# A change to a kernel

A Trainium2 kernel in raw Bass. Each change is traced through the code before it is run; then its result is given, and at the end why.

## The inputs

From the reference program:

~~~python
D_MODEL = 1024
BATCH = 1
SEQ = 512
DEPTH = 1
CHUNK = 64
MAX_STREAM_CHUNKS = 64
POOL_WINDOWS = (2, 4, 8, 16)
POOL_GROUPS = len(POOL_WINDOWS)
D_POOL = D_MODEL // 2
POOL_GW = D_POOL // POOL_GROUPS
D_CONV = D_MODEL // 2
CONV_WIDTH = 31
N_HEADS = 8
QK_NOPE = 64
QK_ROPE = 32
V_HEAD = 64
Q_LORA = 384
KV_LORA = 256
ROPE_THETA = 10000.0
Q_BLOCK = 128
N_BRANCH = 3
OFF_CONV = D_POOL
OFF_Q = OFF_CONV + 2 * D_CONV
OFF_KV = OFF_Q + Q_LORA
OFF_KR = OFF_KV + KV_LORA
OFF_GATE = OFF_KR + QK_ROPE
D_IN = OFF_GATE + N_BRANCH * D_MODEL
IN_SPLITS = (OFF_CONV, OFF_Q, OFF_KV, OFF_KR, OFF_GATE)
N_EXPERTS = 16
N_GROUPS = 4
EXPERTS_PER_GROUP = N_EXPERTS // N_GROUPS
TOPK_GROUPS = 1
TOP_K = 2
D_EXPERT = 512
MOE_BLOCK = 128
D_PLE = 256
DEEPNORM_ALPHA = (2 * DEPTH) ** 0.25
DEEPNORM_BETA = (8 * DEPTH) ** -0.25
LN_EPS = 1e-5
RMS_EPS = 1e-6
DEPTH_2 = 2
N_EVEN = (DEPTH_2 + 1) // 2
N_ODD = DEPTH_2 // 2
ALPHA = (2 * DEPTH_2) ** 0.25
BETA = (8 * DEPTH_2) ** -0.25
def setup_inputs(seed=0):
    out = dict(first_inputs(seed))
    for name, value in second_inputs(seed + 1).items():
        if name != "x":
            out[name + "_2"] = value
    return out
def setup_inputs(seed=0):
    import zlib
    import numpy as np
    out = dict(_drawn_inputs(seed))
    spreads = {}
    factors = {'conv_ln_b': 3.173,
     'q_norm_g': 5.097,
     'kv_norm_g': 4.255,
     'ssm_conv_b_2': 8.0,
     'ssm_d_2': 3.714,
     'ssm_norm_g_2': 8.0,
     'ffn_conv_b_2': 8.0}
    for name, (base, spread) in spreads.items():
        noise = np.random.default_rng([zlib.crc32(name.encode()), seed]).standard_normal(out[name].shape)
        drawn = base * np.exp(spread * noise) if base else spread * noise
        out[name] = jnp.asarray(drawn.astype(out[name].dtype))
    for name, factor in factors.items():
        out[name] = (out[name] * factor).astype(out[name].dtype)
    return out
~~~

## The kernel

This version passes the check below. Parts that the changes do not touch are left out, as marked.

~~~python
from contextlib import ExitStack
import numpy as np
import concourse.bass as bass
from concourse import mybir
F32 = mybir.dt.float32
I32 = mybir.dt.int32
ALU = mybir.AluOpType
ACT = mybir.ActivationFunctionType
AX = mybir.AxisListType
P = 128
S = 512
D = 1024
C8 = D // P
NT = S // P
NS = 4
SLAB = 8
# ... lines 17 to 20 left out
EXPERTS, FE, TOPK = 16, 512, 2
NEEDED = EXPERTS + (TOPK * S - EXPERTS) // P
NB = (NEEDED + 1) // 2 * 2 + 2
MORE_ROUNDS = (NB - 4) // 2
LEAST = (TOPK * S // P + 1) // 2 * 2
ALPHA1 = 2.0 ** 0.25
ALPHA2 = 4.0 ** 0.25
SSM_H, SSM_P, SSM_N = 16, 64, 128
FOX_H = 16
FF = 2816
FT = FF // P
NEG = -1e30
# ... lines 33 to 43 stand in the diff
def starts(rows, k):
    out, at = {}, 0
    for row in rows:
        out[row[0]] = at
        at += row[k]
    return out, at
SLAB0, NSLABS = starts(STAGES, 1)
T0, _ = starts(STAGES, 2)
A0, _ = starts(AUX, 1)
# ... lines 53 to 58 left out
       ("lnf1_g", 8), ("lnf1_b", 8), ("dt_bias", 1), ("a_log", 1), ("b_f", 1), ("router_bias", 16),
       ("router", 128), ("w_dt", 128), ("w_f", 128), ("pool_w", 512)]
PAR0, NPAR = starts(PAR, 1)
CST = [("ident", 128), ("ones", 128), ("mean_p", 128), ("mean_d", 128), ("mask_fox", 128), ("mask_mla", 128), ("mask_ssd", 128), ("invcnt", 64),
       ("before", 128), ("iota", NB), ("tokens", 4),
       ("invfreq", 1), ("sign", 1), ("ln_eps", 1), ("rms_eps", 1), ("zero", 1), ("one", 1), ("halfpi", 1)]
# ... lines 65 to 70 stand in the diff
           DTV=29712, DTE=30224, ACS=30736, TK=31248)
FFN = dict(G=0, PAD=11264, T=13320, SUMS=24576, E=28672)
FOX = dict(QH=0, KH=8192, V=16384, O=20480, PTS=24576, QB=25856, VB=26880, F=27392)
ARENA = 32800
class Count:
    def __init__(self, sem):
        self.sem, self.n, self.i, self.per = sem, 0, None, 0
    def inc(self, ins):
        ins.then_inc(self.sem, 1)
        self.n += 1
    def now(self, back=0):
        return self.n - back if self.i is None else self.i * self.per + (self.n - self.first * self.per - back)
    def enter(self, i, per, first=0):
        self.i, self.per, self.base, self.first = i, per, self.n, first
# ... lines 85 to 87 left out
def lin(i, per, base):
    return base if i is None else i * per + base
def one(ap):
    return ap.rearrange("p o n -> p (o n)")
def build(nc, w_stream, x, p, positions, par, cst, sel16, x_tok, slot_tok, y_slots, out):
    with ExitStack() as ctx:
        def sb(name, cols, dt=F32):
            return ctx.enter_context(nc.sbuf_tensor(name, [P, cols], dt))
        def sem(name):
            return ctx.enter_context(nc.semaphore(name))
        ring = sb("ring", NS * SLAB * P)
        Xt, Rt, SQt = sb("X", C8 * S), sb("R", C8 * S), sb("SQ", C8 * S)
        X, R, SQ = (t[:, :].rearrange("p (c s) -> p c s", s=S) for t in (Xt, Rt, SQt))
        part = sb("part", NPAR)
        cstt = sb("cstt", NCST)
        STD, RSTD = sb("STD", S), sb("RSTD", S)
        stat = sb("stat", 64)
        arena = sb("arena", ARENA)
# ... lines 106 to 111 stand in the diff
        squares_added = sem("squares_added")
        constants_loaded, x_loaded = sem("constants_loaded"), [sem(f"x_loaded{h}") for h in range(2)]
        loaded, p_loaded, sel_loaded = sem("loaded"), sem("p_loaded"), sem("sel_loaded")
        dve_step, act_step = sem("dve_step"), sem("act_step")
        ln_centred, ln_rstd, ln_scaled = sem("ln_centred"), sem("ln_rstd"), sem("ln_scaled")
        ln_squared, ln_done = sem("ln_squared"), sem("ln_done")
        r_centred, r_squared, r_sums, r_mean2, r_var, r_std, r_scaled, x_done = (
            sem(n) for n in ("r_centred", "r_squared", "r_sums", "r_mean2", "r_var", "r_std", "r_scaled", "x_done"))
        conv_in, pads_zero, pool_mixed, rope_q, k_rope, k_rope_in = (
            sem("conv_in"), sem("pads_zero"), sem("pool_mixed"), sem("rope_q"), sem("k_rope"), sem("k_rope_in"))
        att_q, att_v, att_masked, att_max, att_nm, att_rs, att_prob = (
            sem(n) for n in ("att_q", "att_v", "att_masked", "att_max", "att_nm", "att_rs", "att_prob"))
        merged, resid = sem("merged"), sem("resid")
        routed, xtok_sent, slots_known, experts_known, ints, table_zero, table_set, table_read = (
            sem(n) for n in ("routed", "xtok_sent", "slots_known", "experts_known", "ints", "table_zero", "table_set",
                             "table_read"))
        tok_sum, y_filled = sem("tok_sum"), sem("y_filled")
        xg_loaded, yo_sent = [sem(f"xg_loaded{n}") for n in range(2)], [sem(f"yo_sent{n}") for n in range(2)]
        yg_loaded = [sem(f"yg_loaded{n}") for n in range(2 * NT)]
        sc_in, sc_y, xbc_conv, xbc_done, dt_e, dt_ln, a_neg, dt_ready = (
            sem(n) for n in ("sc_in", "sc_y", "xbc_conv", "xbc_done", "dt_e", "dt_ln", "a_neg", "dt_ready"))
        ssd_dx, ssd_prev, ssd_l, ssd_e, ssd_m, ssd_d, ssd_u, dte = (
            sem(n) for n in ("ssd_dx", "ssd_prev", "ssd_l", "ssd_e", "ssd_m", "ssd_d", "ssd_u", "dte"))
        ffn_conv, ffn_g, ffn_silu = sem("ffn_conv"), sem("ffn_g"), sem("ffn_silu")
        st_prod, st_copy, st_sum, st_out, st_weights, st_inputs = (
            sem(n) for n in ("st_prod", "st_copy", "st_sum", "st_out", "st_weights", "st_inputs"))
        f_e, f_ln, f_cum, f_rows, f_ones = (sem(n) for n in ("f_e", "f_ln", "f_cum", "f_rows", "f_ones"))
        out_done = sem("out_done")
# ... lines 140 to 147 left out
        def ar(at, n, w=S, rows=slice(0, P)):
            return arena[rows, at:at + n * w].rearrange("p (c s) -> p c s", s=w)
        ident, ones, mean_p, mean_d = cm("ident"), cm("ones"), cm("mean_p"), cm("mean_d")
        _m, _o, _s, _x, _f = MIX, MOE, SSM, FOX, FFN
# ... lines 152 to 155 left out
        CQ, CKV, KT = ar(_m["CQ"], 3), ar(_m["CKV"], 2), ar(_m["KT"], 2)
# ... lines 157 to 159 left out
        XG, XST, YO = ar(_o["XG"], 2, D), ar(_o["XST"], 2 * C8, P), ar(_o["YO"], 2, D)
        SGB, ACTB, ACTT = (arena[:, _o[n]:_o[n] + S] for n in ("SGB", "ACTB", "ACTT"))
        PG, XTK, YG, MT = ar(_o["PG"], 8), ar(_o["XTK"], 4, D), ar(_o["YG"], 2 * NT, D), ar(_o["MT"], 4, D)
        PLE = ar(_o["PLE"], 2)
        SEL, AFF, CMP, RANK, KEEP, GSC, WTOK = (
            arena[:, _o["SEL"] + a:_o["SEL"] + b] for a, b in
            ((0, 128), (128, 256), (256, 512), (512, 576), (576, 640), (640, 656), (656, 720)))
        DEST, DTMP, CNT, BEND, BSTART, BCMP, BEXP = (
            arena[:, _o["SEL"] + a:_o["SEL"] + b] for a, b in
            ((720, 784), (784, 848), (848, 912), (912, 928), (928, 944), (944, 944 + 16 * NB),
             (944 + 16 * NB, 944 + 17 * NB)))
        RTMP = arena[:, _o["SEL"] + 944 + 17 * NB:_o["SEL"] + 944 + 17 * NB + MORE_ROUNDS]
        RCNT = arena[:, _o["SEL"] + 960 + 17 * NB:_o["SEL"] + 961 + 17 * NB]
        MISC = _o["SEL"] + 961 + 17 * NB
        DMM, DWT, KIN = arena[:, MISC:MISC + 8], arena[:, MISC + 8:MISC + 16], arena[:, MISC + 16:MISC + 80]
        DI, TOKI, BEI, ROUNDS, IDX, ZI = (
# ... lines 176 to 197 stand in the diff
        DTB = ar(_s["DT"], 6)
        DT, DTE, ACS, TK = (arena[:, _s[n]:_s[n] + S] for n in ("DTV", "DTE", "ACS", "TK"))
        IN1, IN2, XA = R[:, 0:2], R[:, 2:4], R[:, 4:8]
        CHP, XP = ar(_s["T"], 2, 514), ar(_s["T"] + 1028, 4, 515)
        FIRST = ar(_s["DT"], 4)
        EB, LB, MB, CSB = R[:, 0:2], R[:, 2:4], R[:, 4:6], R[:, 6:8]
        G, FP, TF = ar(_f["G"], FT), ar(_f["PAD"], 4, 514), ar(_f["T"], 4)
        H = S // 2
        SUMS = {stage: arena[:, at:at + 4096].rearrange("p (b q n) -> p b q n", b=2, q=4)
                for stage, at in (("s_in", _s["SUMS"]), ("up0", _f["SUMS"]), ("up1", _f["SUMS"]))}
        PROD = {stage: arena[:, at:at + H] for stage, at in (("s_in", _s["CB"]), ("up0", _f["E"]), ("up1", _f["E"]))}
        TS = SQt[:, :].rearrange("p (q k s) -> p q k s", q=4, k=4)
        XE = Xt[:, :].rearrange("p (k o s) -> p k o s", o=2, s=S)
        PLAIN = {"s_in": 0, "up0": 2, "up1": 2}
# ... lines 212 to 220 left out
        def st_at(kind, stage, p, n, i=None):
            per, each = dict(prod=(7, 2), copy=(3, 0), sum=(2, 0), out=(3, 2), weights=(1, 0))[kind]
            plain = PLAIN[stage]
            base = ST[stage][kind] + each * plain + per * (p - plain) + n
# ... lines 225 to 227 left out
        def pair_block(slab, q, k):
            at = ((slab + q // 2) % NS) * SLAB * P + (4 * (q % 2) + k) * P
# ... lines 230 to 244 left out
        NORMS = {}
        total = dict(centred=0, n=0, scaled=0, squared=0)
        def norm(name, c, src, dst, g, b, eps, fn=ACT.Identity, sq=SQ):
            last = {"ln2": A0["mout"]}.get(name, 0) + C8 - 1
            index = sum(m["summed"] for m in NORMS.values()) + 1
# ... lines 250 to 266 left out
        HALF = (slice(0, H), slice(H, S))
# ... lines 268 to 278 left out
        def norm_done(name, k=None):
            return NORMS[name]["scaled"] + (NORMS[name]["c"] if k is None else k + 1)
        def conv_gate_tile(m):
            return T0["branch"] + 32 + (m if m < 2 else 2 * m)
        def conv_proj_tile(m):
            return T0["branch"] + 32 + (2 + m if m < 2 else 2 * m + 1)
        block = ctx.enter_context(nc.Block())
        def m_ready(eng, t, i=None, per=0):
            eng.wait_ge(m_full, lin(i, per, t + 1))
        def a_ready(eng, t, i=None, per=0):
            eng.wait_ge(a_full, lin(i, per, t + 1))
        def m_read(eng, t, i=None, per=0):
# ... lines 291 to 296 stand in the diff
            return bank[4 + t % 4]
        @block.sync
        def _(sp):
            sp.dma_start(cstt[:, :], cst).then_inc(constants_loaded, 16)
            for h in range(2):
                sp.dma_start(X[:, 4 * h:4 * h + 4], x[h * S:(h + 1) * S].rearrange("(c p) s -> p c s", p=P))\
                    .then_inc(x_loaded[h], 16)
            sp.dma_start(part[:, :], par).then_inc(loaded, 16)
            sp.dma_start(KR.bitcast(I32), positions).then_inc(loaded, 16)
            def load(slab, row, i=None, per=0):
                if slab >= NS:
                    sp.wait_ge(slab_used, lin(i, per, slab - NS + 1))
                src = w_stream[row] if isinstance(row, int) else w_stream[bass.ds(row, 1)].rearrange("o p n -> p (o n)")
                sp.dma_start(ring[:, (slab % NS) * SLAB * P:(slab % NS + 1) * SLAB * P], src)\
                    .then_inc(slab_full[slab % NS], 16)
            def run(first, last, back):
                rounds = (last - first) // NS
                with sp.Fori(0, rounds) as i:
                    for slab in range(first, first + NS):
                        load(slab, i * NS + (slab - back), i, NS)
                for slab in range(first + rounds * NS, last):
                    load(slab, slab - back)
# ... lines 319 to 346 stand in the diff
                    sp.dma_start(out[k * P:(k + 1) * P, HALF[h]], X[:, k, HALF[h]]).then_inc(out_done, 16)
            sp.wait_ge(out_done, 2 * 16 * C8)
        @block.tensor
        def _(pe):
            st = dict(n=0, b=0, pending=False)
            def weights(width=1, i=None, per=0):
                if st["b"] == 0:
                    slab = st["n"]
                    pe.wait_ge(slab_full[slab % NS], lin(i, 16 * per // NS, 16 * (slab // NS + 1)))
                    st["pending"] = slab > 0
                at = ((st["n"] % NS) * SLAB + st["b"]) * P
                st["b"] += width
                if st["b"] == SLAB:
                    st["b"], st["n"] = 0, st["n"] + 1
                return ring[:, at:at + width * P]
            def signal(ins, final=None):
                if final is not None:
                    ins.then_inc(final, 1)
                elif st["pending"]:
                    ins.then_inc(slab_used, 1)
                    st["pending"] = False
            def tile(t, rhs, i=None, per_t=0, per_s=0, norm=None, ready=None, width=S, within=None):
                if t >= 4:
                    m_read(pe, t - 4, i, per_t)
                for k, r in enumerate(rhs):
# ... lines 372 to 376 left out
                    mm = pe.matmul(mbank(t)[:, 0:width], w, r, start=(k == 0), stop=(k == len(rhs) - 1))
# ... lines 378 to 380 left out
            def loop(rounds, tiles, slabs, body):
                n0 = st["n"]
# ... lines 383 to 386 left out
            def stats(name, waits=(), between=None):
# ... lines 388 to 391 left out
                if n["ln"]:
# ... lines 393 to 395 left out
                    for k, v in enumerate(src):
# ... lines 397 to 400 left out
                        mm = pe.matmul(abank(t)[:, :], ones, v, start=(k == 0), stop=(k == len(src) - 1))
# ... lines 402 to 408 left out
                for k in range(c):
# ... lines 410 to 413 left out
                    mm = pe.matmul(abank(t)[:, :], ones, n["sq"][:, k], start=(k == 0), stop=(k == c - 1))
# ... lines 415 to 445 left out
            def four_by_halves(t0, name, first, second):
                n0 = st["n"]
                for h in range(2):
                    for j in range(4):
                        t, slab = t0 + j, n0 + j
# ... lines 451 to 453 left out
                        for k in range(C8):
                            if j == 0:
                                pe.wait_ge(*done(name, h, k))
                            at = ((slab % NS) * SLAB + k) * P
                            mm = pe.matmul(mbank(t)[:, HALF[h]], ring[:, at:at + P], X[:, k, HALF[h]],
# ... lines 459 to 468 left out
            def attention(name):
# ... lines 470 to 481 left out
                def values(h, i=None):
# ... lines 483 to 485 left out
                    for n, blocks in enumerate((((0, 0), (1, 0), (2, 0), (3, 0)), ((1, 1), (2, 1), (3, 1)),
                                                ((2, 2), (3, 2), (3, 3)))):
                        a_read(pe, t + n - 4, i, per)
                        for m, (q, k) in enumerate(blocks):
                            tr = pe.transpose(abank(t + n)[:, m * P:(m + 1) * P],
# ... lines 491 to 494 left out
                    for k, at in enumerate((0, 512, 896, 1152)):
                        if k < 3:
                            a_read(pe, t + k, i, per)
                        mm = pe.matmul(abank(t + 3)[0:64, k * P:S], a["VB"][:, 4 * (h % 2) + k, :],
# ... lines 499 to 525 left out
            for k in range(2):
                w = weights(4)
                for t in range(NT):
                    mm = pe.matmul(mbank(T0["uv"] + t)[:, :], CKV[:, k, t * P:(t + 1) * P], w,
# ... lines 530 to 541 left out
            def branch(i):
# ... lines 543 to 559 left out
            def route(q):
# ... lines 561 to 563 left out
                for k in range(C8):
                    if q in (0, 2):
                        pe.wait_ge(*done("ln1", q // 2, k))
                    mm = pe.matmul(abank(t)[:, 16 * q:16 * q + 16], X[:, k, q * P:(q + 1) * P],
# ... lines 568 to 570 left out
            def x_by_token():
                for q in range(NT):
                    for half in range(2):
                        t = A0["xtok1"] + 2 * q + half
                        a_read(pe, t - 4)
                        for j in range(4):
                            tr = pe.transpose(abank(t)[:, j * P:(j + 1) * P], X[:, 4 * half + j, q * P:(q + 1) * P],
                                              ident)
                        tr.then_inc(a_full, 1)
# ... lines 580 to 588 left out
            for m in range(4, C8):
                tile(T0["pg"] + m, Xr)
                if m == 5:
                    t = A0["count"]
                    pe.wait_ge(routed, 1)
                    a_read(pe, t - 4)
                    for q in range(NT):
                        for r in range(q + 1):
                            pe.matmul(abank(t)[:, 16 * q:16 * q + 16], cm("before") if r == q else ones,
                                      KIN[:, 16 * r:16 * r + 16], start=(r == 0), stop=(r == q))
                    for r in range(NT):
# ... lines 600 to 642 stand in the diff
            up(0, 1)
# ... lines 644 to 660 stand in the diff
            for k in range(C8):
                t = A0["mout"] + k
                a_read(pe, t - 4)
                for q in range(NT):
                    pe.wait_ge(tok_sum, q + 1)
                    tr = pe.transpose(abank(t)[:, q * P:(q + 1) * P], MT[:, q, k * P:(k + 1) * P], ident)
                tr.then_inc(a_full, 1)
            stats("ln2", [(resid, 1)])
            t = A0["dt"]
            a_read(pe, t - 4)
            for k in range(C8):
                pe.wait_ge(ln_done, norm_done("ln2", k))
                mm = pe.matmul(abank(t)[0:16, :], pmat("w_dt", k, 16), X[:, k], start=(k == 0), stop=(k == C8 - 1))
            mm.then_inc(a_full, 1)
            def seven_products(stage, norm):
                n0, plain, t0 = st["n"], PLAIN[stage], ST[stage]["inputs"]
# ... lines 677 to 683 left out
                def eight_products():
                    for h in range(2):
                        for n in range(4):
                            slab = n0 + 2 * (n // 2)
# ... lines 688 to 692 left out
                            for k in range(C8):
# ... lines 694 to 696 left out
                                mm = pe.matmul(st_bank(stage, n)[:, HALF[h]], pair_block(slab, q, k // 2),
# ... lines 698 to 704 left out
                def pair(p, i, first=False):
                    slab = n0 + 2 * p
                    def total(q, k):
                        return SUMS[stage][:, p % 2, q, k * P:(k + 1) * P]
                    def product(out, w, v, start, used=0, normed=False, between=None):
                        for k in range(4):
# ... lines 711 to 714 left out
                            mm = pe.matmul(out, w(k), v(k), start=start and k == 0, stop=k == 3,
# ... lines 716 to 755 left out
            def sout_first(n):
# ... lines 757 to 761 left out
                for k in range(C8):
                    mm = pe.matmul(mbank(t)[:, :], weights(1), YY[:, k], start=(k == 0), stop=(n < 4 and k == C8 - 1))
                    signal(mm, m_full if n < 4 and k == C8 - 1 else None)
            def sout_more(m, g):
                t = T0["sout"] + 4 + m
                for k in range(4):
                    w = weights(1)
                    pe.wait_ge(ln_done, norm_done(f"grms{g}", k))
                    mm = pe.matmul(mbank(t)[:, :], w, YY[:, 8 + 4 * g + k], start=False, stop=(g == 1 and k == 3))
# ... lines 771 to 774 left out
            for n, src in enumerate((ACS, DT, DTE)):
                for c in range(NT):
                    tr = pe.transpose(abank(t)[:, 64 * n + 16 * c:64 * n + 16 * c + 16],
# ... lines 778 to 781 left out
            for g in range(2):
                t = A0["btok"] + g
                a_read(pe, t - 4)
                for c in range(NT):
                    tr = pe.transpose(abank(t)[:, c * P:(c + 1) * P], XBC[:, 8 + g, c * P:(c + 1) * P], ident)
                tr.then_inc(a_full, 1)
            for c in range(NT):
                for g in range(2):
                    t = A0["xtok"] + 2 * c + g
                    a_read(pe, t - 4)
                    for j in range(4):
                        tr = pe.transpose(abank(t)[:, j * P:(j + 1) * P], XBC[:, 4 * g + j, c * P:(c + 1) * P], ident)
                    tr.then_inc(a_full, 1)
            for g in range(2):
                t = A0["cb"] + g
                a_read(pe, t - 4)
                for c in range(NT):
                    cs = slice(c * P, (c + 1) * P)
                    mm = pe.matmul(abank(t)[:, cs], XBC[:, 8 + g, cs], XBC[:, 10 + g, cs], start=True, stop=True)
# ... lines 801 to 821 left out
            for j in range(C8):
# ... lines 823 to 833 left out
                for c in range(NT):
                    cs = slice(c * P, (c + 1) * P)
                    for h in (2 * j, 2 * j + 1):
                        r = slice(64 * (h % 2), 64 * (h % 2) + 64)
                        mm = pe.matmul(abank(t)[r, cs], XDT[:, c, h * 64:h * 64 + 64], MB[:, h % 2, cs],
                                       start=True, stop=(c == 0))
                    for h in (2 * j, 2 * j + 1):
                        r = slice(64 * (h % 2), 64 * (h % 2) + 64)
                        f = slice((h % 8) * 64, (h % 8) * 64 + 64)
                        if c:
                            mm = pe.matmul(abank(t)[r, cs], SQ[:, 2 * (c - 1) + h // 8, f], CSB[:, h % 2, cs],
# ... lines 845 to 889 left out
        def _(act):
# ... lines 891 to 1034 left out
            with act.Fori(0, 2) as i:
                for m in range(C8):
# ... lines 1037 to 1039 left out
                    act.activation(MSG[:, m % 2], mbank(t)[:, :], ACT.Sigmoid,
                                   bias=part[:, bass.ds(i * 8 + (PAR0["b_gate"] + m), 1)]).then_inc(m_out[t % 4], 1)
            def conv_gate(m):
                t = conv_gate_tile(m)
                m_read(act, conv_proj_tile(m - 2) if m >= 2 else T0["branch"] + 29 + 2 * m)
                m_ready(act, t)
                act.activation(MSG[:, m % 2], mbank(t)[:, :], ACT.Sigmoid, bias=pc("b_gate", 16 + m))\
                    .then_inc(m_out[t % 4], 1)
# ... lines 1048 to 1053 left out
            act.activation(AFF[:, 0:64], abank(t)[:, 0:64], ACT.Sigmoid).then_inc(a_out[t % 4], 1)
            for q in range(NT):
                for half in range(2):
                    t = A0["xtok1"] + 2 * q + half
                    a_ready(act, t)
                    act.activation(XTK[:, q, half * S:(half + 1) * S], abank(t)[:, :], ACT.Copy)\
                        .then_inc(a_out[t % 4], 1)
            for n in range(4, 8):
                a_read(act, A0["xtok1"] + n)
            act.dma_start(x_tok.rearrange("(q p) d -> p q d", p=P), XTK).then_inc(xtok_sent, 16)
            for m in range(C8):
                t = T0["pg"] + m
                m_ready(act, t)
# ... lines 1067 to 1089 stand in the diff
            silu(1)
            finish(0)
            silu(2)
            finish(1)
            silu(3)
            finish(2)
            rounds = rounds_to_run(act)
            with act.Fori(0, rounds) as i:
                silu(4, i)
# ... lines 1099 to 1108 stand in the diff
                a_ready(act, t)
                act.activation(b[0:16, 0], abank(t)[0:16, :], ACT.Identity, bias=pc(bias, 0, slice(0, 16)))\
                    .then_inc(a_out[t % 4], 1)
            def log1p_exp(b, n):
                act.wait_ge(dt_ln, 2 * n + 1)
# ... lines 1114 to 1117 left out
            def to_ends():
                act.wait_ge(dte, 1)
                for c in range(NT):
                    last = ACS[0:16, (c + 1) * P - 1:(c + 1) * P]
# ... lines 1122 to 1124 left out
            def copies(stage, p, i=None):
                a, e, b, c = (st_bank(stage, n)[:, 0:H] for n in range(4))
                act.wait_ge(st_prod, st_at("prod", stage, p, 1, i))
                act.activation(b, a, ACT.Copy).then_inc(st_copy, 1)
                act.wait_ge(st_prod, st_at("prod", stage, p, 2, i))
                act.activation(PROD[stage], e, ACT.Copy).then_inc(st_copy, 1)
                act.wait_ge(st_prod, st_at("prod", stage, p, 3, i))
                act.activation(c, b, ACT.Copy).then_inc(st_copy, 1)
# ... lines 1133 to 1266 left out
        def _(dve):
# ... lines 1268 to 1270 left out
            def norm_dve(name):
                n = NORMS[name]
                t = A0[name]
                if n["ln"]:
                    a_ready(dve, t)
                    for k in range(n["c"]):
                        ins = dve.scalar_tensor_tensor(out=n["src"][:, k], in0=abank(t)[:, :],
# ... lines 1278 to 1337 left out
            def add_up(k):
                if k:
                    sync()
                    ins = dve.tensor_tensor(SQ[:, 0], R[:, 0] if k == 1 else SQ[:, 0], R[:, k], ALU.add)
# ... lines 1342 to 1372 left out
            def residual_norm(name):
# ... lines 1374 to 1378 left out
                def shift(m):
                    if name == "lnm0" and m >= 4:
                        ins = dve.tensor_tensor(base(m), base(m), abank(t0)[:, :], ALU.subtract)
                    else:
                        ins = dve.scalar_tensor_tensor(out=base(m), in0=base(m), scalar=alpha, in1=abank(t0)[:, :],
# ... lines 1384 to 1400 left out
                def add_square(m, h):
# ... lines 1402 to 1404 left out
                    ins = dve.tensor_tensor(SUMSQ[:, cs], SUMSQ[:, cs], square_of(m)[:, cs], ALU.add)
# ... lines 1406 to 1416 left out
                def centre(h):
                    t, cs = t0 + 1 + 2 * h, HALF[h]
                    for k in range(C8):
                        ins = dve.tensor_tensor(R[:, k, cs], R[:, k, cs], abank(t)[:, 0:H], ALU.subtract)
# ... lines 1421 to 1659 left out
            for q in range(NT):
                c = slice(16 * q, 16 * q + 16)
                ins = dve.scalar_tensor_tensor(out=DEST[:, c], in0=BSTART, scalar=float(P), in1=abank(t)[:, c],
# ... lines 1663 to 1665 left out
            ins.then_inc(a_out[t % 4], 1)
            sync()
            a_read(dve, t)
            dve.tensor_scalar(BEI, BEXP, float(EXPERTS - 1), None, ALU.min).then_inc(experts_known, 1)
# ... lines 1670 to 1681 left out
                    step.inc(dve.scalar_tensor_tensor(out=CMP[:, 64 * n + 16 * q:64 * n + 16 * q + 16], in0=DEST[:, c],
                                                      scalar=DMM[:, 4 * n + q:4 * n + q + 1], in1=WTOK[:, c],
                                                      op0=ALU.is_equal, op1=ALU.mult))
            sync()
            step.inc(dve.tensor_reduce(DWT, CMP[:, 0:128].rearrange("p (q e) -> p q e", e=16), AX.X, ALU.add))
# ... lines 1687 to 1710 stand in the diff
                half_out(b - 1, i)
            x_evacuate(0)
            x_evacuate(1)
            product(0)
            block_of_slots(1)
            block_of_slots(2)
            block_of_slots(3)
            rounds = rounds_to_run(dve)
# ... lines 1719 to 1727 stand in the diff
                m_ready(dve, t)
                dve.tensor_tensor(PG[:, m], PG[:, m], mbank(t)[:, :], ALU.mult).then_inc(m_out[t % 4], 1)
                m_read(dve, t)
                step.inc(dve.scalar_tensor_tensor(out=R[:, m], in0=X[:, m], scalar=ALPHA1, in1=PG[:, m],
                                                  op0=ALU.mult, op1=ALU.add))
            def token_outputs(q):
                for n in range(2):
                    dve.wait_ge(yg_loaded[2 * q + n], 16)
                    y, w = YG[:, 2 * q + n], DWT[:, 4 * n + q:4 * n + q + 1]
                    if n == 0:
                        step.inc(dve.tensor_scalar(MT[:, q], y, w, None, ALU.mult))
# ... lines 1739 to 1748 left out
            for k in range(C8):
# ... lines 1750 to 1753 left out
                dve.tensor_tensor(R[:, k], R[:, k], abank(t)[:, :], ALU.add).then_inc(a_out[t % 4], 1)
# ... lines 1755 to 1840 left out
            for q in range(6):
                shared_sums("s_in", 12 + q, XP[:, 2 * (q % 2) + 1, 3 + H:3 + S])
                tiles_ready("s_in", 12 + q)
                for t in (2 * q, 2 * q + 1):
# ... lines 1845 to 1848 left out
                    for j in (2, 1, 0):
                        sync()
                        ins = dve.scalar_tensor_tensor(out=XA[:, t % 4], in0=XP[:, t % 4, j:j + S],
# ... lines 1852 to 1996 left out
        def _(pool):
            def attention(name):
                a = ATT[name]
                def copies(h, i=None):
# ... lines 2001 to 2004 left out
                    pool.wait_ge(att_q, lin(i, 2, a["h0"] + h + 1))
                    if h >= 2 or i is not None:
                        pool.wait_ge(a_full, lin(i, 8, A0[name] + 4 * (h - 2) + 4))
                    at = h * 64 if i is None else None
                    v = a["V"][:, :, at:at + 64] if i is None else a["V"][:, :, bass.ds(i * 128 + h * 64, 64)]
                    pool.tensor_copy(a["VB"][:, 4 * (h % 2):4 * (h % 2) + 4, :], v).then_inc(att_v, 1)
                    pool.wait_ge(att_v, lin(i, 2, a["h0"] + h + 1))
# ... lines 2012 to 2028 left out
            for n in range(2 * NT):
                pool.indirect_dma_start(slot_tok, bass.IndirectOffsetOnAxis(ap=DI[:, n:n + 1], axis=0),
                                        TOKI[:, n % NT:n % NT + 1], None).then_inc(table_set, 16)
            pool.wait_ge(table_set, 16 * 2 * NT)
            pool.dma_start(IDX, slot_tok.rearrange("(b p) o -> p (b o)", p=P), allow_slow_non_contiguous=True)\
# ... lines 2034 to 2049 stand in the diff
                    pool.indirect_dma_start(YG[:, g], None, y_slots.rearrange("b p d -> (b p) d"),
                                            bass.IndirectOffsetOnAxis(ap=DI[:, 4 * n + q:4 * n + q + 1], axis=0))\
                        .then_inc(yg_loaded[g], 16)
            pool.wait_ge(a_full, A0["ln2"])
            pool.dma_start(SEL16[0:16, :], sel16).then_inc(sel_loaded, 16)
            pool.wait_ge(xbc_done, 12)
            for h in range(SSM_H):
                pool.wait_ge(ssd_u, h + 1)
                if h >= 2:
                    a_ready(pool, pair_tile(h // 2 - 1))
# ... lines 2060 to 2083 left out
def _stream(a):
# ... lines 2085 to 2116 left out
    for at in (0, 4 * D, 3 * D):
# ... lines 2118 to 2127 left out
    def ffn(i):
        up = a["ffn_w_up_2"][i]
        r = []
        for m in range(FT):
            r += _pair(up, m * P, FF + m * P)
        return r + _last_again(_tiles(a["ffn_w_down_2"][i]))
    b += ffn(0)
# ... lines 2135 to 2141 stand in the diff
        out[n // SLAB, :, n % SLAB] = x
    return out.reshape(rows, P, SLAB * P)
def _params(a):
    part = np.zeros((P, NPAR), np.float32)
    def put(name, v):
        part[:v.shape[0], PAR0[name]:PAR0[name] + v.shape[1]] = v
# ... lines 2148 to 2173 left out
    def rows(w):
# ... lines 2175 to 2227 left out
~~~

## The check

Each version is built for the chip and then run in the instruction-level simulator with its race detector on. The run must end, and the outputs must be finite and agree with the reference within bounds. A version can fail by a data race, a semaphore race, a deadlock, NaN or inf, wrong values, a read of memory that it has not written, or a refusal by the build. The simulator fills memory that was never written with NaN and refuses most reads of bytes that still belong to an earlier tile.

## Change 1, to the kernel above

~~~diff
--- before.py
+++ after.py
@@ -33,11 +33,11 @@
 TWO_PI = 2.0 * np.pi
 MAGIC = 1.5 * 2.0 ** 23
 STAGES = [("in", 19, 19), ("uq", 3, 8), ("uk", 1, 4), ("uv", 1, 4), ("att", 0, 4 * HEADS1),
-          ("branch", 36, 48), ("wout", 12, 12), ("pg", 8, 8), ("moe", 12 * NB, 4 * NB), ("pp", 2, 8),
+          ("branch", 36, 48), ("wout", 12, 12), ("pg", 8, 8), ("pp", 2, 8),
           ("s_in", 44, 0), ("sout", 20, 16), ("up0", 44, 0), ("down0", 33, 12), ("fqk", 16, 16), ("fv", 8, 8),
           ("fatt", 0, 4 * FOX_H), ("fout", 12, 12), ("up1", 44, 0), ("down1", 33, 12)]
 AUX = [("ln_in", 2), ("qrms", 1), ("kvrms", 1), ("poolw", 4), ("att", 4 * HEADS1), ("convln", 2), ("ln1", 5),
-       ("route", 1), ("xtok1", 8), ("count", 1), ("moe", 4 * NB + 3), ("mout", 8), ("ln2", 2),
+       ("route", 1), ("xtok1", 8), ("count", 1), ("mout", 8), ("ln2", 2),
        ("dt", 1), ("acst", 1), ("btok", 2), ("xtok", 8), ("cb", 2),
        ("state", 6), ("head", 25), ("grms1", 1), ("lnm0", 5), ("lnf0", 5), ("f", 1),
        ("fatt", 4 * FOX_H), ("lnm1", 5), ("lnf1", 5)]
@@ -65,6 +65,7 @@
 CST0, NCST = starts(CST, 1)
 MIX = dict(ZB=0, ZP=6144, UP=8320, PW=10432, CQ=11488, CKV=13024, KT=14048, KR=15072, COS=15584,
            SIN=16096, QH=16608, KH=20704, V=24800, RT=26848, QB=27872, VB=28896, PTS=29408, SG=30688, MG=16608)
+ES = 12
 MOE = dict(XG=0, XST=2048, YO=4096, SGB=6144, ACTB=6656, ACTT=7168, PG=7680, XTK=11776, SEL=15872, MT=17920,
            YG=22016, PLE=31712)
 SSM = dict(ZS=0, XBC=4096, Y=10240, SUMS=14336, T=18432, BT=18432, XDT=19456, ONE=23568, CB=25616, DT=26640,
@@ -106,6 +107,10 @@
         bank = [ctx.enter_context(nc.psum_tensor(f"bank{i}", [P, S], F32)) for i in range(8)]
         slab_full = [sem(f"slab_full{i}") for i in range(NS)]
         slab_used = sem("slab_used")
+        e_full, e_used = [sem(f"e_full{i}") for i in range(ES)], sem("e_used")
+        e_mfull, e_afull, x_index, pool_waited = (
+            sem(n) for n in ("e_mfull", "e_afull", "x_index", "pool_waited"))
+        e_mout, e_aout = [sem(f"e_mout{i}") for i in range(4)], [sem(f"e_aout{i}") for i in range(4)]
         m_full, a_full = sem("m_full"), sem("a_full")
         m_out = [sem(f"m_out{i}") for i in range(4)]
         a_out = [sem(f"a_out{i}") for i in range(4)]
@@ -176,22 +181,24 @@
             arena[:, MISC + a:MISC + b].bitcast(I32) for a, b in
             ((80, 88), (88, 92), (92, 92 + NB), (92 + NB, 93 + NB), (93 + NB, 94 + 2 * NB),
              (94 + 2 * NB, 95 + 3 * NB)))
+        LAST = 3
         def gate_tile(b):
-            return T0["moe"] + (4 * b - 2 if b else 0)
-        def down_tile(b):
-            return T0["moe"] + (4 * b + 4 if b < NB - 1 else 4 * NB - 2)
+            return 4 * b - 2 if b else 0
+        def down_tile(b, last=False):
+            return 4 * b + (2 if last else 4)
         def xt_tile(b):
-            return A0["moe"] + (4 * b - 1 if b >= 2 else 3 * b)
+            return 4 * b - 1 if b >= 2 else 3 * b
         def actt_tile(b):
-            return A0["moe"] + 4 * b + 6
+            return 4 * b + 6
+        def up_slab(b):
+            return 12 * b - 4 if b else 0
+        def down_slab(b, last=False):
+            return 12 * b + (8 if last else 16)
+        ERING = arena[:, _o["MT"]:_o["MT"] + ES * SLAB * P]
+        XIDX = arena[:, MISC + 95 + 3 * NB:MISC + 97 + 3 * NB].bitcast(I32)
         def rounds_to_run(eng):
             eng.wait_ge(experts_known, 1)
             return eng.value_load(ROUNDS[0:1, 0:1], min_val=(LEAST - 4) // 2, max_val=MORE_ROUNDS - 1)
-        def count_skipped(eng, rounds, counts):
-            with eng.Fori(rounds, MORE_ROUNDS) as i:
-                for s, each, base in counts:
-                    eng.wait_ge(s, i * each + base)
-                    eng.sem_inc(s, each)
         ZS, XBC, BT, CBS = ar(_s["ZS"], 8), ar(_s["XBC"], 12), ar(_s["BT"], 2), ar(_s["CB"], 2)
         XDT, DX, SEL16 = ar(_s["XDT"], 4, 1024), R[:, 0:6], arena[:, _s["ONE"]:_s["ONE"] + 2048]
         YY = ar(_s["Y"], 16)
@@ -291,6 +298,14 @@
             eng.wait_ge(m_out[t % 4], lin(i, per // 4, t // 4 + 1))
         def a_read(eng, t, i=None, per=0):
             eng.wait_ge(a_out[t % 4], lin(i, per // 4, t // 4 + 1))
+        def em_ready(eng, t, i=None):
+            eng.wait_ge(e_mfull, lin(i, 8, t + 1))
+        def ea_ready(eng, t, i=None):
+            eng.wait_ge(e_afull, lin(i, 8, t + 1))
+        def em_read(eng, t, i=None):
+            eng.wait_ge(e_mout[t % 4], lin(i, 2, t // 4 + 1))
+        def ea_read(eng, t, i=None):
+            eng.wait_ge(e_aout[t % 4], lin(i, 2, t // 4 + 1))
         def mbank(t):
             return bank[t % 4]
         def abank(t):
@@ -319,28 +334,34 @@
             for slab in range(NS):
                 load(slab, slab)
             sp.dma_start(PLE, p.rearrange("(c p) s -> p c s", p=P)).then_inc(p_loaded, 16)
-            m0 = SLAB0["moe"]
+            m0 = SLAB0["pp"]
             run(NS, m0, 0)
             def expert(b, i=None, k=0):
                 col = BEI[0:1, b:b + 1] if i is None else BEI[0:1, bass.ds(i * 2 + k, 1)]
                 return sp.value_load(col, min_val=0, max_val=EXPERTS - 1)
-            def loads(b, e, part_, at, i=None):
-                for j in range(8 if part_ == "up" else 4):
-                    row = e * 12 + (m0 + j + (0 if part_ == "up" else 8))
-                    load(m0 + at + j, row, i, 24)
+            def loads(e, slab0, n, row0, i=None):
+                for j in range(n):
+                    slab = slab0 + j
+                    if slab >= ES:
+                        sp.wait_ge(e_used, lin(i, 24, slab - ES + 1))
+                    row = e * 12 + (m0 + row0 + j)
+                    sp.dma_start(ERING[:, (slab % ES) * SLAB * P:(slab % ES + 1) * SLAB * P],
+                                 w_stream[bass.ds(row, 1)].rearrange("o p n -> p (o n)"))\
+                        .then_inc(e_full[slab % ES], 16)
             rounds = rounds_to_run(sp)
-            loads(0, expert(0), "up", 0)
+            loads(expert(0), up_slab(0), 8, 0)
             for b in (1, 2, 3):
-                loads(b, expert(b), "up", 12 * b - 4)
-                loads(b - 1, expert(b - 1), "down", 12 * b + 4)
+                loads(expert(b), up_slab(b), 8, 0)
+                loads(expert(b - 1), down_slab(b - 1), 4, 8)
+            back = -12 * EXPERTS
+            for slab in range(m0, m0 + NS):
+                load(slab, slab - back)
             with sp.Fori(0, rounds) as i:
                 for b in (4, 5):
-                    loads(b, expert(b, i, b), "up", 12 * b - 4, i)
-                    loads(b - 1, expert(b - 1, i, b - 1), "down", 12 * b + 4, i)
-            before = m0 + 44
-            count_skipped(sp, rounds, [(slab_full[n], 6 * 16, 16 * ((before - n + NS - 1) // NS)) for n in range(NS)])
-            loads(NB - 1, expert(3, rounds, 3), "down", 12 * NB - 4)
-            run(SLAB0["pp"], NSLABS, 12 * (NB - EXPERTS))
+                    loads(expert(b, i, b), up_slab(b), 8, 0, i)
+                    loads(expert(b - 1, i, b - 1), down_slab(b - 1), 4, 8, i)
+            loads(expert(LAST, rounds, LAST), down_slab(LAST, True), 4, 8, rounds)
+            run(m0 + NS, NSLABS, back)
             for h in range(2):
                 for k in range(C8):
                     sp.wait_ge(*done("lnf1", h, k))
@@ -600,43 +621,56 @@
                         mm = pe.matmul(abank(t)[:, 64:80], ones, KIN[:, 16 * r:16 * r + 16],
                                        start=(r == 0), stop=(r == NT - 1))
                     mm.then_inc(a_full, 1)
-            def wide(t, lhs, i=None):
-                m_read(pe, t - 4, i, 8)
+            def wide(t, lhs, slab0, i=None):
+                if t >= 4:
+                    em_read(pe, t - 4, i)
                 for k, w_ in enumerate(lhs):
-                    w = weights(4, i, 24)
-                    mm = pe.matmul(mbank(t)[:, :], w_, w, start=(k == 0), stop=(k == len(lhs) - 1))
-                    signal(mm, m_full if k == len(lhs) - 1 else None)
+                    slab = slab0 + k // 2
+                    if k % 2 == 0:
+                        pe.wait_ge(e_full[slab % ES], lin(i, 32, 16 * (slab // ES + 1)))
+                    at = (slab % ES) * SLAB * P + (k % 2) * S
+                    mm = pe.matmul(bank[t % 4][:, :], w_, ERING[:, at:at + S], start=(k == 0), stop=(k == len(lhs) - 1))
+                    if k % 2 == 0 and slab > 0:
+                        mm.then_inc(e_used, 1)
+                mm.then_inc(e_mfull, 1)
             def x_transposes(b, i=None):
                 pe.wait_ge(xg_loaded[b % 2], lin(i, 16, 16 * (b // 2 + 1)))
                 for n in range(3):
                     t = xt_tile(b) + n
-                    a_read(pe, t - 4, i, 8)
+                    if t >= 4:
+                        ea_read(pe, t - 4, i)
                     for j in range(3 * n, min(3 * n + 3, C8)):
                         tr = pe.transpose(abank(t)[:, (j - 3 * n) * P:(j - 3 * n + 1) * P],
                                           XG[:, b % 2, j * P:(j + 1) * P], ident)
-                    tr.then_inc(a_full, 1)
+                    tr.then_inc(e_afull, 1)
             def act_transposes(b, i=None):
                 t = actt_tile(b)
-                m_read(pe, gate_tile(b) + 1, i, 8)
-                a_read(pe, t - 4, i, 8)
+                em_read(pe, gate_tile(b) + 1, i)
+                ea_read(pe, t - 4, i)
                 for j in range(4):
                     tr = pe.transpose(abank(t)[:, j * P:(j + 1) * P], ACTB[:, j * P:(j + 1) * P], ident)
-                tr.then_inc(a_full, 1)
+                tr.then_inc(e_afull, 1)
             def up(b, half, i=None):
                 if half == 0:
                     for n in range(3):
-                        a_read(pe, xt_tile(b) + n, i, 8)
-                wide(gate_tile(b) + half, [XST[:, C8 * (b % 2) + k] for k in range(C8)], i)
-            def down(b, i=None):
-                a_read(pe, actt_tile(b), i, 8)
+                        ea_read(pe, xt_tile(b) + n, i)
+                wide(gate_tile(b) + half, [XST[:, C8 * (b % 2) + k] for k in range(C8)], up_slab(b) + 4 * half, i)
+            def down(b, i=None, last=False):
+                ea_read(pe, actt_tile(b), i)
                 for half in range(2):
-                    wide(down_tile(b) + half, [ACTT[:, k * P:(k + 1) * P] for k in range(4)], i)
+                    wide(down_tile(b, last) + half, [ACTT[:, k * P:(k + 1) * P] for k in range(4)],
+                         down_slab(b, last) + 2 * half, i)
             def block_of_slots(b, i=None):
                 up(b, 0, i)
                 act_transposes(b - 1, i)
                 x_transposes(b + 1, i)
                 up(b, 1, i)
                 down(b - 1, i)
+            for m in range(4, C8):
+                m_read(pe, T0["pg"] + m)
+            for n in range(5, C8):
+                a_read(pe, A0["xtok1"] + n)
+            a_read(pe, A0["count"])
             x_transposes(0)
             up(0, 0)
             x_transposes(1)
@@ -644,17 +678,14 @@
             block_of_slots(1)
             block_of_slots(2)
             block_of_slots(3)
-            n0 = st["n"]
             rounds = rounds_to_run(pe)
             with pe.Fori(0, rounds) as i:
                 block_of_slots(4, i)
                 block_of_slots(5, i)
-            assert st["n"] == n0 + 24 and st["b"] == 0
-            st["n"] = n0 + 24 * MORE_ROUNDS
-            count_skipped(pe, rounds, [(m_full, 8, T0["moe"] + 14), (a_full, 8, A0["moe"] + 18),
-                                       (slab_used, 24, SLAB0["moe"] + 43)])
-            act_transposes(NB - 1)
-            down(NB - 1)
+            act_transposes(LAST, rounds)
+            down(LAST, rounds, True)
+            for n in range(4):
+                em_read(pe, down_tile(LAST, True) - 2 + n, rounds)
             pe.wait_ge(p_loaded, 16)
             for m in range(C8):
                 tile(T0["pp"] + m, [PLE[:, k] for k in range(2)])
@@ -1067,23 +1098,21 @@
                 act.activation(PG[:, m], mbank(t)[:, :], ACT.Sigmoid).then_inc(m_out[t % 4], 1)
             def silu(b, i=None):
                 t = gate_tile(b)
-                if b or i is not None:
-                    m_read(act, gate_tile(b - 1) + 1, i, 8)
-                m_ready(act, t, i, 8)
-                act.activation(SGB, mbank(t)[:, :], ACT.Silu).then_inc(m_out[t % 4], 1)
-            def finish(b, i=None, rounds=None):
+                if b:
+                    em_read(act, gate_tile(b - 1) + 1, i)
+                em_ready(act, t, i)
+                act.activation(SGB, bank[t % 4][:, :], ACT.Silu).then_inc(e_mout[t % 4], 1)
+            def finish(b, i=None, last=False):
                 t = actt_tile(b)
-                a_ready(act, t, i, 8)
-                act.activation(ACTT, abank(t)[:, :], ACT.Copy).then_inc(a_out[t % 4], 1)
-                t = down_tile(b)
-                if b >= 2 or i is not None:
-                    act.wait_ge(yo_sent[b % 2], lin(i, 16, 16 * (b // 2)) if b >= 2 else i * 16)
-                m_ready(act, t, i, 8)
-                act.activation(YO[:, b % 2, 0:S], mbank(t)[:, :], ACT.Copy).then_inc(m_out[t % 4], 1)
-                m_read(act, t, i, 8)
-                m_read(act, t + 1, i, 8)
-                if rounds is not None:
-                    i, b = rounds, 3
+                ea_ready(act, t, i)
+                act.activation(ACTT, abank(t)[:, :], ACT.Copy).then_inc(e_aout[t % 4], 1)
+                t = down_tile(b, last)
+                if b >= 2:
+                    act.wait_ge(yo_sent[b % 2], lin(i, 16, 16 * (b // 2)))
+                em_ready(act, t, i)
+                act.activation(YO[:, b % 2, 0:S], bank[t % 4][:, :], ACT.Copy).then_inc(e_mout[t % 4], 1)
+                em_read(act, t, i)
+                em_read(act, t + 1, i)
                 dst = y_slots[b] if i is None else y_slots[bass.ds(i * 2 + b, 1)].rearrange("o p d -> p (o d)")
                 act.dma_start(dst, YO[:, b % 2]).then_inc(yo_sent[b % 2], 16)
             silu(0)
@@ -1099,10 +1128,7 @@
                 finish(3, i)
                 silu(5, i)
                 finish(4, i)
-            count_skipped(act, rounds, [(m_out[t % 4], 2, t // 4 + 1) for t in (gate_tile(3), down_tile(2))] +
-                          [(a_out[actt_tile(2) % 4], 2, actt_tile(2) // 4 + 1),
-                           (yo_sent[0], 16, 32), (yo_sent[1], 16, 16)])
-            finish(NB - 1, None, rounds)
+            finish(LAST, rounds, True)
             norm_act("ln2")
             def log1p_in(b, src_tile, bias):
                 t = A0[src_tile]
@@ -1687,24 +1713,24 @@
             def x_evacuate(b, i=None):
                 for n in range(3):
                     t = xt_tile(b) + n
-                    a_ready(dve, t, i, 8)
+                    ea_ready(dve, t, i)
                     w = min(3, C8 - 3 * n)
                     at = C8 * (b % 2) + 3 * n
                     dve.tensor_copy(XST[:, at:at + w], abank(t)[:, 0:w * P].rearrange("p (k s) -> p k s", s=P))\
-                        .then_inc(a_out[t % 4], 1)
+                        .then_inc(e_aout[t % 4], 1)
             def product(b, i=None):
                 t = gate_tile(b) + 1
-                m_read(dve, t - 1, i, 8)
-                m_ready(dve, t, i, 8)
-                if b or i is not None:
-                    a_ready(dve, actt_tile(b - 1), i, 8)
-                dve.tensor_tensor(ACTB, mbank(t)[:, :], SGB, ALU.mult).then_inc(m_out[t % 4], 1)
-            def half_out(b, i=None):
-                t = down_tile(b) + 1
+                em_read(dve, t - 1, i)
+                em_ready(dve, t, i)
+                if b:
+                    ea_ready(dve, actt_tile(b - 1), i)
+                dve.tensor_tensor(ACTB, bank[t % 4][:, :], SGB, ALU.mult).then_inc(e_mout[t % 4], 1)
+            def half_out(b, i=None, last=False):
+                t = down_tile(b, last) + 1
                 if b >= 2:
                     dve.wait_ge(yo_sent[b % 2], lin(i, 16, 16 * (b // 2)))
-                m_ready(dve, t, i, 8)
-                dve.tensor_copy(YO[:, b % 2, S:D], mbank(t)[:, :]).then_inc(m_out[t % 4], 1)
+                em_ready(dve, t, i)
+                dve.tensor_copy(YO[:, b % 2, S:D], bank[t % 4][:, :]).then_inc(e_mout[t % 4], 1)
             def block_of_slots(b, i=None):
                 x_evacuate(b + 1, i)
                 product(b, i)
@@ -1719,9 +1745,7 @@
             with dve.Fori(0, rounds) as i:
                 block_of_slots(4, i)
                 block_of_slots(5, i)
-            count_skipped(dve, rounds, [(m_out[t % 4], 2, t // 4 + 1) for t in (gate_tile(3) + 1, down_tile(2) + 1)] +
-                          [(a_out[t % 4], 2, t // 4 + 1) for t in range(xt_tile(4), xt_tile(4) + 3)])
-            half_out(NB - 1)
+            half_out(LAST, rounds, True)
             def ple(m):
                 t = T0["pp"] + m
                 m_read(dve, T0["pg"] + m)
@@ -2034,16 +2058,29 @@
                 .then_inc(table_read, 16)
             pool.wait_ge(table_read, 16)
             pool.wait_ge(xtok_sent, 16)
-            for b in range(NB - 1):
+            def gather(b, i=None):
                 if b >= 2:
-                    a_ready(pool, xt_tile(b - 2) + 2)
-                    pool.wait_ge(xg_loaded[b % 2], 16 * (b // 2))
+                    ea_ready(pool, xt_tile(b - 2) + 2, i)
+                    pool.wait_ge(xg_loaded[b % 2], lin(i, 16, 16 * (b // 2)))
+                index = IDX[:, b:b + 1]
+                if i is not None:
+                    index = XIDX[:, b % 2:b % 2 + 1]
+                    pool.tensor_copy(index, IDX[:, bass.ds(i * 2 + b, 1)]).then_inc(x_index, 1)
+                    pool.wait_ge(x_index, i * 2 + (b - 4))
+                    pool.sem_inc(pool_waited, 1)
                 pool.indirect_dma_start(XG[:, b % 2], None, x_tok,
-                                        bass.IndirectOffsetOnAxis(ap=IDX[:, b:b + 1], axis=0))\
+                                        bass.IndirectOffsetOnAxis(ap=index, axis=0))\
                     .then_inc(xg_loaded[b % 2], 16)
+            for b in range(5):
+                gather(b)
+            rounds = rounds_to_run(pool)
+            with pool.Fori(0, rounds) as i:
+                gather(5, i)
+                gather(6, i)
             pool.wait_ge(y_filled, 16)
             for n in range(2):
-                pool.wait_ge(yo_sent[n], 16 * ((NB + 1 - n) // 2))
+                pool.wait_ge(yo_sent[n], lin(rounds, 16, 32))
+            pool.sem_inc(pool_waited, 1)
             for q in range(NT):
                 for n in range(2):
                     g = 2 * q + n
@@ -2135,7 +2172,7 @@
     fox = a["fox_w_in_2"][0]
     b += _tiles(fox, 0, 2 * D) + _wide(fox[:, 2 * D:3 * D], 512) + _last_again(_tiles(a["fox_w_out_2"][0]))
     b += ffn(1)
-    rows = NSLABS - 12 * (NB - EXPERTS)
+    rows = NSLABS + 12 * EXPERTS
     assert len(b) == rows * SLAB, (len(b), rows * SLAB)
     out = np.empty((rows, P, SLAB, P), np.float32)
     for n, x in enumerate(b):
~~~

### Trace

1. Hunks in order.
 - STAGES and AUX lose "moe", so `T0`, `A0` and `SLAB0` shift.
 - `ES = 12`.
 - New semaphores: `e_full` (12), `e_used`, `e_mfull`, `e_afull`, `x_index`, `pool_waited`, `e_mout` (4), `e_aout` (4).
 - Local tile and slab numbering, `ERING` over arena from MT, `XIDX`; `count_skipped` goes.
 - Helpers `em_ready`, `ea_ready`, `em_read`, `ea_read`.
 - SP: expert loads into `ERING`; slabs `m0` to `m0+3` of the old ring loaded before the round loop.
 - PE: `wide` on `ERING`, guards before and after the experts.
 - ACT and DVE: the same work on the new semaphores, with `LAST`.
 - Pool: `gather`, run only as often as needed, index copied to `XIDX`.
 - Host: row count `NSLABS + 12 * EXPERTS`.

2. Numbers. NEEDED = 16 + 1008//128 = 23, NB = 26, MORE_ROUNDS = 11, LEAST = 8. `rounds` lies between (8-4)//2 = 2 and 10, so the loop always runs at least twice. m0 = SLAB0["pp"] = 19+3+1+1+36+12+8 = 80.

3. Space and names. MISC = 15872+961+442 = 17275. `ZI` ends at 17275+95+78 = 17448, and `XIDX` takes 17448 to 17450, below MT = 17920. `ERING` takes 17920 to 17920+12288 = 30208, which is exactly MT plus YG. PLE starts at 31712. Printed semaphores plus the 25 new ones make about 130, under the 256 on the core, of which some are reserved. These close.

4. Do YG and MT get written while PE still reads `ERING`? Pool waits `yo_sent[n]` at `lin(rounds, 16, 32)`. Executed blocks are 4+2·rounds, so each parity sends 2+rounds times. The last send follows `em_read` of both last down tiles, so PE has finished. MT is written after `yg_loaded`. Closed. The source of the `y_filled` transfer is in lines left out.

5. Matmul tiles. Block 0 uses 0 and 1; block 1 uses 2, 3 and then down(0) at 4, 5; block 3 uses 10, 11, 12, 13. Each trip adds 8. The last down is 14 and 15 plus 8·rounds. `e_mout[0]` and `[2]` are incremented by ACT only, `[1]` and `[3]` by DVE only. The closing loop waits tiles 12 to 15 (+8·rounds), all four banks, before pp reuses them. Closed.

6. Auxiliary tiles. x(0) is 0-2, x(1) is 3-5, actt(0) is 6, x(2) is 7-9, actt(2) is 14, x(4) is 15-17, actt(3) is 18; a trip adds 8. The final `act_transposes(LAST, rounds)` is 18+8·rounds. At the start PE waits `xtok1`+5..7 and `count`, the four latest tiles. At the end, are x tiles 15-17 read before "mout" reuses those banks? There is no direct wait, but DVE evacuates them ahead of `half_out(LAST, ...)`, whose `e_mout[3]` increment PE awaits. The Trainium skill's tensor engine page calls the Vector queue strict FIFO. Closed.

7. Gathers. Blocks 0-4 come first, then 5+2i and 6+2i; the last is 4+2·rounds, which is what `x_transposes(b+1)` needs. In trip 0, `gather(5)` waits `xg_loaded[1]` at 32 (blocks 1 and 3) and `gather(6)` waits `xg_loaded[0]` at 48 (blocks 0, 2, 4), so `XIDX` is free before each copy. The copy's completion is awaited at `x_index` 1 and 2, plus 2 a trip. The largest column is 24. Closed.

8. Expert ring. PE waits `e_full[slab % 12]` at 16·(slab//12+1), plus 32 a trip; 24 slabs over 12 slots is two fills, or 32. `e_used` reaches n at slab n's first matmul, and the load of slab s waits s-11. Before the loop SP loads ups 0..3 and downs 0..2, slabs 0 to 43; slab 43 waits `e_used` 32, which PE reaches in block 3's `up(3, 1)` (slab 36 starts there). No block here.

9. Old ring around the experts. After those loads SP runs `for slab in range(m0, m0 + NS): load(slab, slab - back)`, slabs 80, 81, 82, 83. `load` does `sp.wait_ge(slab_used, ... slab - NS + 1)`, so the waits are 77, 78, 79 and 80. The row is slab + 192, and 80 + 12·16 = 272, so the data rows are right. Question: can `slab_used` reach 80 before the experts end?

10. Who increments `slab_used`? `weights` sets `st["pending"] = slab > 0` when a slab is opened, and `signal` increments `slab_used` once at a non-final matmul while pending is set. So slab n's early matmul announces that slab n-1 is free. Slab 0 gives none; on this path, after slab n's early matmul the count is n. Slabs before pp are 0 to 79, so the count at the end of pg is 79.
 Cross-check against the removed line `(slab_used, 24, SLAB0["moe"] + 43)`: after 44 expert slabs beyond the first 80, the base was 80+43 = 123 out of 124 slabs, the same off-by-one. Parts of `tile` and of `four_by_halves` are left out. An additional increment there would let every later load overwrite a slab before its successor announces it free, against the rule in `load`.

11. Where does increment 80 come from? Only from slab 80's first matmul, which is pp's `tile(T0["pp"] + m, ...)`. The new `wide` uses `e_used` and never touches `slab_used`. In PE's program pp comes after `block_of_slots(4, i)`, `block_of_slots(5, i)`, the last down, and the `em_read` guards.

12. What does SP still owe PE? The `with sp.Fori(0, rounds)` loads stand after `load(83)` in SP's program. With rounds at least 2, PE's first trip opens expert slab up_slab(4) = 44, slot 44 % 12 = 8, waiting for `e_full[8]` at 16·(44//12+1) = 64. Before the loop slot 8 was filled by slabs 8, 20 and 32 only, giving 48. Slab 44's load is behind SP's wait for `slab_used` 80.
 So SP waits for PE to start pp, and PE waits for SP to load slab 44. Neither wait has another source of increments. The cycle holds on every schedule and every legal value of `rounds`. Slabs 80 to 82 alone would not have blocked (79 is reached by slab 79's early matmul); the fourth load closes the cycle.

13. Remaining places. The final `run(m0 + NS, NSLABS, back)` continues at 84 with the same row offset. ACT and DVE would stall in turn on `e_mfull` and `e_afull`, and Pool on `e_afull`, as followers. The auxiliary shift of 107 tiles changes later banks by one modulo four, but the printed waits and `abank` use the same index. No earlier failure appears.

14. Weighing. Numbering, gathers, banks and memory overlap close. The one fault is the prefetch of old-ring slab 83 ahead of the round loop, certain and met in the first trip. The forecast is a hang, with SP at `slab_used` ≥ 80 and PE at `e_full[8]` ≥ 64.

Verdict before the run: it deadlocks (chance of passing: 4 in 100).

### Result

The version deadlocked.

~~~text
DeadlockException: Deadlock detected!
simulate(): machine quiescent with 39 timeline(s) still parked — deadlock:
  core 0 I-12902: parked on SemWait { wait: SyncWait { sync_type: semaphore, id: 119, ant_name: Some("e_afull"), wait_mode: sem_ge_reg, wait_value: None, wait_reg: Some("Pool_tmp_12367") }, receive_overhead_ns: 8 }
  core 0 I-2470: parked on SemWait { wait: SyncWait { sync_type: semaphore, id: 113, ant_name: Some("e_full8"), wait_mode: sem_ge_reg, wait_value: None, wait_reg: Some("PE_tmp_2467") }, receive_overhead_ns: 29 }
  core 0 I-543: parked on SemWait { wait: SyncWait { sync_type: semaphore, id: 104, ant_name: Some("slab_used"), wait_mode: sem_ge_imm, wait_value: Some(80), wait_reg: None }, receive_overhead_ns: 0 }
  core 0 I-6457: parked on SemWait { wait: SyncWait { sync_type: semaphore, id: 118, ant_name: Some("e_mfull"), wait_mode: sem_ge_reg, wait_value: None, wait_reg: Some("Activation_tmp_6454") }, receive_overhead_ns: 8 }
[cut]
~~~

## Trying a fix

Step 12 found it: I-543 is SP's wait for `slab_used` 80 in `load(83)`; I-2470 is PE's `e_full8` wait in the first trip, behind which only slab 44's unissued load stands. `e_mfull` and `e_afull` follow. Only the fourth load must move behind the expert loads.

~~~diff
--- before.py
+++ after.py
@@ -355,5 +355,5 @@
                 loads(expert(b - 1), down_slab(b - 1), 4, 8)
             back = -12 * EXPERTS
-            for slab in range(m0, m0 + NS):
+            for slab in range(m0, m0 + NS - 1):
                 load(slab, slab - back)
             with sp.Fori(0, rounds) as i:
@@ -362,5 +362,5 @@
                     loads(expert(b - 1, i, b - 1), down_slab(b - 1), 4, 8, i)
             loads(expert(LAST, rounds, LAST), down_slab(LAST, True), 4, 8, rounds)
-            run(m0 + NS, NSLABS, back)
+            run(m0 + NS - 1, NSLABS, back)
             for h in range(2):
                 for k in range(C8):
~~~

Slabs 80 to 82 wait for at most `slab_used` 79, which the message shows was reached, since SP parked at 80. Slab 83 now follows every expert load, so PE can reach pp and supply 80. `run` takes its slot, row and count from each slab number, so starting at 83 keeps them. The remaining risk is a fault behind the hang: shifted auxiliary banks or the left-out source of `y_filled` under `ERING`. Chance of passing: 77 in 100.

The patched version passed the check.

The pass confirms that slabs 80 to 82 can be loaded early and that slab 83 can follow the expert loads. It also clears the risks the forecast named, within this check; the patched version was not run on a chip. The patch cures the fault and gives up only slab 83's early load. The tensor engine could instead release slab 79 after pg, if slab 80 then gave no second increment.

## Why change 1 failed

The rule comes from the code: `st["pending"] = slab > 0` lets a slab be counted free only by a matmul of its successor, while one engine issues its loads in program order. Before the change, expert slabs used the same ring in the order of their use, so each load's count came from slabs already issued or from `count_skipped`. A chip would hang too, since the debugging page of the Trainium skill lists unsatisfiable semaphore waits as a cause (not run).

The trace in hindsight. Steps 9 to 12 decided it, and their cause stands.

Step 8 is false in one place: it puts `e_used` 32 "in block 3's `up(3, 1)` (slab 36 starts there)". `up_slab(3)` is 32, so slab 32's first matmul in `up(3, 0)` gives 32; the absence of a block before the loop still holds.

Step 10 rested partly on left-out lines of `tile`; the parked wait at 80 settles that no extra increment came. Step 12's remark that slabs 80 to 82 would not block is borne out by the patched version. The trace named no second fault, and the run showed none.

To carry over. When a prefetch for a later phase is moved ahead of a loop on an in-order issuing engine, compute the count each prefetched load waits for and check that it is reached before the consumer needs anything issued behind it. Here a slab is counted as free only when its successor starts, so a ring of NS slots allows NS - 1 early loads.
